# A change to a kernel

A Trainium2 kernel in raw Bass. Each change is traced through the code before it is run; then its result is given, and at the end why.

## The inputs

From the reference program:

~~~python
D_MODEL = 1024
BATCH = 1
SEQ = 1024
DEPTH = 1
DEC_BATCH = 8
DEC_SEQ = 1
PAST_LEN = 8192
PAGE_SIZE = 128
EPS = 1e-6
POOL_GROUPS = 4
POOL_IN = D_MODEL // 2
POOL_GC = POOL_IN // POOL_GROUPS
POOL_OUT_GC = D_MODEL // POOL_GROUPS
POOL_WINDOWS = (2, 4, 8, 16)
POOL_HIST = max(POOL_WINDOWS) - 1
RET_HEADS = 4
RET_DK = D_MODEL // 8
RET_DV = D_MODEL // RET_HEADS
RET_CHUNK = 128
ROPE_BASE = 10000.0
N_GROUPS = 4
EXPERTS_PER_GROUP = 8
N_EXPERTS = N_GROUPS * EXPERTS_PER_GROUP
TOP_K_EXPERT = 2
D_EXPERT = D_MODEL // 4
MOE_BLOCK = 128
QK_W = RET_HEADS * RET_DK
V_W = RET_HEADS * RET_DV
IN_SPLITS = (POOL_IN, POOL_IN + QK_W, POOL_IN + 2 * QK_W, POOL_IN + 2 * QK_W + V_W, POOL_IN + 2 * QK_W + V_W + D_MODEL)
IN_WIDTH = POOL_IN + 2 * QK_W + V_W + 2 * D_MODEL
kernel_name = 'hybrid_pool_retention_hmoe_step'
_drawn_inputs = setup_inputs
def setup_inputs(seed: int = 0) -> dict:
    key = jax.random.key(seed)
    ks = jax.random.split(key, 18)
    def nrm(k, shape, scale):
        return jax.random.normal(k, shape, jnp.float32) * scale
    return {
        'x_prompt': nrm(ks[0], (BATCH, SEQ, D_MODEL), 1.0),
        'x_sample': nrm(ks[1], (DEC_BATCH, DEC_SEQ, D_MODEL), 1.0),
        'state_pool': nrm(ks[2], (DEPTH, DEC_BATCH, POOL_HIST, POOL_IN), 1.0),
        'state_ret': nrm(ks[3], (DEPTH, DEC_BATCH, RET_HEADS, RET_DK, RET_DV), 0.5),
        'g_mix': 1.0 + nrm(ks[4], (DEPTH, D_MODEL), 0.05),
        'w_in': nrm(ks[5], (DEPTH, D_MODEL, IN_WIDTH), D_MODEL ** -0.5),
        'w_pool': nrm(ks[6], (DEPTH, POOL_GROUPS, POOL_GC, POOL_OUT_GC), POOL_GC ** -0.5),
        'pool_scale': 1.0 + nrm(ks[7], (DEPTH, D_MODEL), 0.1),
        'ret_gn': 1.0 + nrm(ks[8], (DEPTH, D_MODEL), 0.05),
        'w_out': nrm(ks[9], (DEPTH, D_MODEL, D_MODEL), D_MODEL ** -0.5),
        'g_ffn': 1.0 + nrm(ks[10], (DEPTH, D_MODEL), 0.05),
        'w_grp': nrm(ks[11], (DEPTH, D_MODEL, N_GROUPS), D_MODEL ** -0.5),
        'w_exp': nrm(ks[12], (DEPTH, D_MODEL, N_GROUPS, EXPERTS_PER_GROUP), D_MODEL ** -0.5),
        'w1': nrm(ks[13], (DEPTH, N_EXPERTS, D_MODEL, D_EXPERT), D_MODEL ** -0.5),
        'w3': nrm(ks[14], (DEPTH, N_EXPERTS, D_MODEL, D_EXPERT), D_MODEL ** -0.5),
        'w2': nrm(ks[15], (DEPTH, N_EXPERTS, D_EXPERT, D_MODEL), D_EXPERT ** -0.5),
        'g_final': 1.0 + nrm(ks[16], (D_MODEL,), 0.05),
    }
def setup_inputs(seed=0):
    import zlib
    import numpy as np
    out = dict(_drawn_inputs(seed))
    spreads = {}
    factors = {}
    for name, (base, spread) in spreads.items():
        noise = np.random.default_rng([zlib.crc32(name.encode()), seed]).standard_normal(out[name].shape)
        drawn = base * np.exp(spread * noise) if base else spread * noise
        out[name] = __import__('jax').numpy.asarray(drawn.astype(out[name].dtype))
    for name, factor in factors.items():
        out[name] = (out[name] * factor).astype(out[name].dtype)
    return out
~~~

## The kernel

This version passes the check below. Parts that the changes do not touch are left out, as marked.

~~~python
from contextlib import ExitStack
import numpy as np
import concourse.bass as bass
from concourse import mybir
F32 = mybir.dt.float32
F32R = mybir.dt.float32r
BF16 = mybir.dt.bfloat16
I32 = mybir.dt.int32
ALU = mybir.AluOpType
ACT = mybir.ActivationFunctionType
AX = mybir.AxisListType.X
P = 128
D = 1024
KT = D // P
SEQ, NB, NTOK = 1024, 8, 1032
NT = 9
CH = SEQ // P
TC = NTOK // 3
H = 4
DV = 256
EPS = 1e-6
HIST = 15
SPAN = HIST + SEQ + 16 * NB
LAST = NTOK - P
Q3 = 96
NE, EPG, FE = 32, 8, 256
SPILL = 16
NBLK = NE + SPILL
SLOTS = 4
# ... lines 30 to 35 stand in the diff
    pos = np.concatenate([np.arange(SEQ), np.full(NB, PAST)]).astype(np.float32)
    ang = (pos[:, None] * freqs[None, :]).astype(np.float32).astype(np.float64)
    cs = np.zeros((P, 2, NTOK), np.float32)
    cs[:half, 0] = cs[half:, 0] = np.cos(ang).T
    cs[:half, 1] = np.sin(ang).T
    cs[half:, 1] = -np.sin(ang).T
    log_g = np.log(1.0 - 2.0 ** (-5.0 - np.arange(H)))
    i = np.arange(P)
    scale = P ** -0.5
# ... lines 45 to 62 left out
    m[:, IOTA:IOTA + SPILL + 4] = np.arange(SPILL + 4)[None, :]
    m[:, PLACE:PLACE + P] = (8 * (i // 64) + i // 4 % 8 + 16 * (i % 4 + 4 * (i // 32 % 2)))[None, :]
    m[:, REV:REV + 8] = 8 - np.arange(8)[None, :]
    m[:, THR:THR + 8] = 128.0 * (np.arange(8)[None, :] + 1)
    tok = np.arange(NT)[None, :] * P + i[:, None]
    m[:, PAIR:PAIR + 2 * NT] = 2 * i[:, None] + np.arange(2 * NT)[None, :] % 2
# ... lines 69 to 75 stand in the diff
THR = REV + 8
PAIR = THR + 8
LIVE = PAIR + 2 * NT
TILE = LIVE + 2 * NT
QMASK = TILE + 2 * NT
KMASK = QMASK + NB * 32
IOTA = KMASK + NB
MISC = IOTA + SPILL + 4
class Region:
    def __init__(self, nc, start, size):
        self.nc, self.at, self.end, self.where = nc, start, start + size, {}
    def place(self, name, shape, dtype):
        t = self.nc.alloc_sbuf_tensor_at(name, list(shape), dtype, offset=self.at)
        self.where[name] = self.at
        self.at += -(-int(np.prod(shape[1:])) * 4 // 32) * 32
        assert self.at <= self.end, (name, self.at - self.end)
        return t
# ... lines 93 to 95 left out
    def do(self, ins):
        ins.then_inc(self.sem, 1)
        self.n += 1
        self.eng.wait_ge(self.sem, self.base + self.n)
        if self.carrier is not None:
            self.eng.sem_inc(self.carrier, 1)
    def round_(self, start, index, per):
        self.base, self.n = start + index * per, 0
def newton_rsqrt(steps, eng, x, y, half, t, rounds=3):
    steps.do(eng.tensor_scalar(half, x, -0.5, None, ALU.mult))
    for r in range(rounds):
# ... lines 107 to 109 left out
        last = eng.tensor_tensor(y, y, t, ALU.mult)
# ... lines 111 to 113 left out
NEWTON = 12
# ... lines 115 to 123 left out
def step_kernel(nc, x_prompt, x_sample, state_pool, state_ret, g_mix, w_in, w_pool, pool_scale, ret_gn,
# ... lines 125 to 133 left out
    with ExitStack() as ctx:
        def sem(name):
            return ctx.enter_context(nc.semaphore(name))
        banks = [ctx.enter_context(nc.psum_tensor(f"bank{i}", [P, 512], F32)) for i in range(8)]
        base = -(-nc.sbuf_base // 32) * 32
        size = (nc.sbuf_top - base) // 32 * 32
        ctx.enter_context(nc.sbuf_tensor("arena", [P, size // 4], F32))
        whole = Region(nc, base, size)
        misc = whole.place("misc", [P, MISC], F32)
        small = whole.place("small", [P, 96], F32)
        bits = whole.place("bits", [P, 32], I32)
        at_hT = whole.at
        hT = [whole.place(n, [P, KT, NTOK], F32R) for n in ("hT_hi", "hT_lo")]
        at_W = whole.at
        wuqk = [whole.place(n, [P, 3, KT, P], F32R) for n in ("wuqk_hi", "wuqk_lo")]
        at_vg = whole.at
        wvg = [whole.place(n, [P, 3, KT, DV], F32R) for n in ("wvg_lo", "wvg_hi")][::-1]
        wvg_raw = nc.alloc_sbuf_tensor_at("wvg_raw", [P, 3, KT, DV], F32, offset=at_vg)
        raw = [whole.place(f"raw{i}", [P, 512], F32) for i in range(3)]
        at_small = whole.at
        ra = Region(nc, at_vg, 2 * 3 * KT * DV * 4)
# ... lines 155 to 157 left out
        rb = Region(nc, at_small, whole.end - at_small)
        cs = rb.place("cs", [P, 2, NTOK], F32)
        hc = rb.place("hc", [P, H, HCW], F32)
        gn_b = rb.place("gn_b", [P, D], F32)
        line = [rb.place(f"line{i}", [P, SPAN + 1], F32) for i in range(3)]
        qT = rb.place("qT", [P, NTOK], F32)
        kT = rb.place("kT", [P, NTOK], F32)
        qx = [rb.place(f"qx{i}", [P, P], F32) for i in range(2)]
# ... lines 166 to 172 stand in the diff
        sgn = [t[:, DV:2 * DV] for t in sg]
        kz = [rb.place(f"kz{i}", [P, P], F32) for i in range(2)]
        scm = [rb.place(f"scm{i}", [P, P], F32) for i in range(2)]
        onorm = rb.place("onorm", [P, DV], F32)
        pgate = rb.place("pgate", [P, DV], F32)
        mixed = [rb.place(f"mixed{i}", [P, DV], F32) for i in range(2)]
        uout = rb.place("uout", [P, 2, P], F32)
# ... lines 180 to 186 stand in the diff
        at_rest = rh.at
        mT = [[rh.place(f"mT_{n}{i}", [P, KT, P], F32R) for n in ("hi", "lo")] for i in range(2)]
        mi = [rh.place(f"mixed_in{i}", [P, D], F32) for i in range(2)]
        rw = Region(nc, at_W, 2 * 3 * KT * (P + DV) * 4)
        wo = [[rw.place(f"wo_{n}{k}", [P, D], F32R) for n in ("hi", "lo")] for k in range(KT)]
        wo_raw = [nc.alloc_sbuf_tensor_at(f"wo_raw{k}", [P, D], F32, offset=rw.where[f"wo_lo{k}"])
# ... lines 193 to 208 left out
        rc.at = max(rc.at, at_small + 4 * (3 * D + 2 * D + 4 * D + 4 * FE + 5 * FE))
# ... lines 210 to 266 left out
        STAT, MEAN, VAR, GUESS, HALF, TMP, NOW, GCOL, EPSC, GFCOL = 48, 54, 55, 56, 57, 58, 60, 72, 80, 84
# ... lines 268 to 274 left out
                                  bias=small[:, EPSC:EPSC + 1])
        def turned(g, k):
            return banks[2 + (KT * g + k) % 6]
        ident = misc[:, IDENT:IDENT + P]
# ... lines 279 to 284 stand in the diff
        rows_in = [sem(f"rows_in{t}") for t in range(NT)]
        raw_in = [sem(f"raw_in{i}") for i in range(3)]
        misc_in = sem("misc_in")
# ... lines 288 to 309 left out
        by_act = {n: sem(n) for n in (
            "sq_done", "h_hi", "w_hi", "u_ev", "hist_ev", "ut_ev", "kz_ev", "v_ev", "sig_done",
            "m_hi", "sq2_done", "h2a_ev", "exp_done", "up_hi", "down_hi", "xT_hi_ev", "sig2_done", "aT_hi_ev",
            "y_ev", "sq3_done",
# ... lines 314 to 320 stand in the diff
        by_pool = {n: sem(n) for n in (
            "sgn_done", "sum_done", "icol_done",
            "parts_ready")}
        by_sp = {n: sem(n) for n in ("head_stored",)}
        S = {**by_pe, **by_act, **by_dve, **by_pool, **by_sp}
# ... lines 326 to 331 left out
        def after(n):
            return max(n, 0) + 1 if isinstance(n, int) else n + 1
# ... lines 334 to 362 left out
        def round_wout_rest(act, ks):
            for k in ks:
                act.wait_ge(wo_in[k - 3], 16)
                act.activation(wo[k][0][:, :], wo_raw[k - 3][:, :], ACT.Copy).then_inc(S["w_hi"], 1)
# ... lines 367 to 373 left out
        def round_wout(act, q):
            act.wait_ge(raw_in[q % 3], slot_count(H, q))
            act.activation(wout_half(q, 0), raw[q % 3][:, :], ACT.Copy).then_inc(S["w_hi"], 1)
# ... lines 377 to 429 left out
        def load_mixed(sp, t):
# ... lines 431 to 434 left out
            if t == CH:
                sp.dma_start(mi[s][0:NB, :], mixed_d[SEQ:NTOK, :]).then_inc(mi_in[s], 16)
            else:
                sp.dma_start(mi[s][:, :], mixed_d[t * P:(t + 1) * P, :]).then_inc(mi_in[s], 16)
        def load_x(sp, t):
# ... lines 440 to 442 left out
            if t == CH:
                sp.dma_start(xr[s][0:NB, :], x_s).then_inc(xr_in[s], 16)
            else:
                sp.dma_start(xr[s][:, :], x_p[t * P:(t + 1) * P, :]).then_inc(xr_in[s], 16)
        def first_loads_c(sp, i):
            if i == 0:
                sp.wait_ge(S["v_mm"], after(9 * H))
# ... lines 450 to 458 left out
        def stage_c_sp(sp):
            sp.wait_ge(S["sum_done"], after(9 * H))
            sp.dma_start(gffn_b[:, :], g_ffn[0:1, :].to_broadcast([P, D])).then_inc(route_in, 16)
# ... lines 462 to 490 left out
            sp.dma_start(gfin_b[:, :], g_final.unsqueeze(0).to_broadcast([P, D])).then_inc(gains_in, 16)
# ... lines 492 to 511 left out
        def stage_c_act(act):
            act.wait_ge(S["v_mm"], after(9 * H))
            round_wout_rest(act, range(3, 4))
            def high(t):
                s = t % 2
                for b in range(2):
                    act.wait_ge(S["ct_mm"], after(2 * t + b + 1))
                    act.wait_ge(S["w_mm"], after(t - 1))
                    act.activation(mT[s][0][:, 4 * b:4 * b + 4, :].rearrange("p k n -> p (k n)"), banks[b][:, :],
                                   ACT.Copy).then_inc(S["m_hi"], 1)
# ... lines 522 to 572 left out
            def y_out_of_psum(b, s2):
# ... lines 574 to 578 left out
                for n in range(2):
                    if end:
                        act.wait_ge(S["down_used"], after(4 * b + 2 * n + 2))
                    act.activation(yb[s2][:, n * 512:(n + 1) * 512], banks[5 + n][:, :], ACT.Identity,
                                   scale=slot_w[:, bass.ds(b, 1)]).then_inc(S["y_ev"], 1)
# ... lines 584 to 647 left out
        def stage_c_pe(pe, last_samples):
            pe.wait_ge(S["sig_done"], after(9 * H))
            def mixed_over(t):
                s = t % 2
                for b in range(2):
# ... lines 653 to 655 left out
                    for j in range(4):
                        mm = pe.transpose(banks[b][:, j * P:(j + 1) * P], mi[s][:, (4 * b + j) * P:(4 * b + j + 1) * P],
                                          ident)
                    mm.then_inc(S["ct_mm"], 1)
            def out_product(t, ks):
# ... lines 661 to 664 left out
                for k in ks:
                    if t == 0:
                        pe.wait_ge(S["w_lo"], after(WOUT0 + (2 * k + 2 if k < 3 else 4 + k)))
                    for xi, wi in ((0, 0), (0, 1), (1, 0)):
                        for n in range(2):
                            mm = pe.matmul(banks[4 - 2 * s + n][:, :], mT[s][xi][:, k, :],
# ... lines 671 to 676 left out
            def x2_over(t, b):
# ... lines 678 to 683 left out
                for j in range(4):
                    k = 4 * b + j
                    mm = pe.transpose(out[:, j * P:(j + 1) * P], x2[:, t, k * P:(k + 1) * P], ident)
                mm.then_inc(S["t2_mm"], 1)
            def router(t):
# ... lines 689 to 694 left out
                for k in range(KT):
                    mm = pe.matmul(banks[7][:, at:at + 36], h2T[t % 2][:, k, :], wr[:, k, :], start=(k == 0),
                                   stop=(k == KT - 1))
                mm.then_inc(S["l_mm"], 1)
            def count(t):
# ... lines 700 to 702 left out
                mm = pe.matmul(banks[7][:, at:at + NE], count_b[:, 0, :], both_b[:, t, :], start=True, stop=(t == 0))
                if t > 0:
                    pe.wait_ge(S["before_done"], after(t))
                    mm = pe.matmul(banks[7][:, at:at + NE], count_b[:, 1, :], before_b[:, t, :], start=False, stop=True)
                mm.then_inc(S["count_mm"], 1)
            def listing(t):
                pe.wait_ge(S["hot_done"], after(t + 1))
                for j in range(2):
                    for a in range(2):
                        mm = pe.matmul(banks[2][:, 0:NE], slot_hot[:, t, j, :], planes[:, t, a, j, :],
# ... lines 713 to 752 left out
            def spill_list():
                pe.wait_ge(S["spill_hot"], after(1))
                for i in range(2 * NT):
                    mm = pe.matmul(banks[0][:, 0:6 * SPILL], ov_hot[:, i, :], ov_planes[:, i, :], start=(i == 0),
                                   stop=(i == 2 * NT - 1))
                mm.then_inc(S["spill_mm"], 1)
            def x_over(b, slot, used):
                pe.wait_ge(xg_in[slot], 16 * used)
                view = xg[slot][:, :].rearrange("p (d k) -> p k d", k=KT)
                for n in range(2):
                    pe.wait_ge(S["xT_lo_ev"], after(2 * (b - 1) + n + 1))
                    for j in range(4):
                        mm = pe.transpose(banks[n][:, j * P:(j + 1) * P], view[:, 4 * n + j, :], ident)
                    mm.then_inc(S["xt2_mm"], 1)
            def up(b, slot, s2, ks=range(KT)):
                pe.wait_ge(S["a_done"], after(b - 1))
                out = banks[2 + s2][:, :].rearrange("p (j f) -> p j f", j=2)
                for k in ks:
# ... lines 771 to 774 left out
                    mm = three(pe, out, [t[:, k, :] for t in xT[s2]], [w13_hi[:, k, :, :], w13_lo[slot][:, :, k, :]],
                               k == 0, k == KT - 1)
                    mm.then_inc(S["up_used"], 1)
            def a_over(b, s2):
# ... lines 779 to 781 left out
                for i in range(2):
                    mm = pe.transpose(banks[4][:, i * P:(i + 1) * P], view[:, i, :], ident)
                mm.then_inc(S["at_mm"], 1)
            def down(b, slot, s2):
                pe.wait_ge(S["aT_lo_ev"], after(b + 1))
                pe.wait_ge(S["y_ev"], after(2 * b))
                for j in range(4):
# ... lines 789 to 791 left out
                    mm = three(pe, banks[5 + q][:, :], [t[:, i, :] for t in aT[s2]],
                               [w2_hi[:, j, :], w2_lo[slot][:, i, q * 512:(q + 1) * 512]], i == 0, i == 1)
                    mm.then_inc(S["down_used"], 1)
            def weight_list():
                pe.wait_ge(S["hot_done"], after(NT + 1))
                for i in range(2 * NT):
                    mm = pe.matmul(banks[7][:, 0:3 * NE], slot_hot[:, i // 2, i % 2, :],
# ... lines 799 to 832 left out
        def stage_c_dve(dve):
            steps = Steps(dve, steps_c)
# ... lines 835 to 969 left out
            def up_low(b, slot, q):
                dve.wait_ge(S["up_hi"], after(UPS * b + q + 1))
                whole_w, hi, lo = up_piece(slot, q)
                dve.tensor_tensor(lo, whole_w, hi, ALU.subtract).then_inc(S["up_lo"], 1)
            def down_low(b, slot, q):
                dve.wait_ge(S["down_hi"], after(DOWNS * b + q + 1))
                whole_w, hi, lo = down_piece(slot, q)
                dve.tensor_tensor(lo, whole_w, hi, ALU.subtract).then_inc(S["down_lo"], 1)
            def x_low(b, s2):
                for n in range(2):
                    dve.wait_ge(S["xT_hi_ev"], after(2 * b + n + 1))
                    hi, lo = (t[:, 4 * n:4 * n + 4, :].rearrange("p k n -> p (k n)") for t in xT[s2])
# ... lines 982 to 987 left out
            def a_low(b, s2):
                dve.wait_ge(S["aT_hi_ev"], after(b + 1))
                hi, lo = (t[:, :, :].rearrange("p i n -> p (i n)") for t in aT[s2])
# ... lines 991 to 1091 left out
        def stage_c_pool(pool):
# ... lines 1093 to 1105 left out
            def gather(b, slot, used, index):
# ... lines 1107 to 1116 left out
                pool.indirect_dma_start(
                    out=xg[slot][:, :], out_offset=None, in_=h2_d,
                    in_offset=bass.IndirectOffsetOnAxis(ap=index[:, :], axis=0),
                    bounds_check=NTOK - 1, oob_is_err=False).then_inc(xg_in[slot], 16)
            def scatter(b, s2, index):
# ... lines 1122 to 1128 left out
                pool.indirect_dma_start(
                    out=sum_d, out_offset=bass.IndirectOffsetOnAxis(ap=index[:, :], axis=0),
                    in_=yb[s2][:, :], in_offset=None,
                    bounds_check=NTOK - 1, oob_is_err=False, compute_op=ALU.add).then_inc(sum_out, 16)
# ... lines 1133 to 1152 left out
        def _(sp):
# ... lines 1154 to 1157 left out
            sp.dma_start(misc[:, 0:P], c_misc[:, 0:P]).then_inc(const_in[0], 16)
# ... lines 1159 to 1171 left out
            sp.dma_start(xall[0:P - NB, CH, :], x_p[LAST:SEQ, :]).then_inc(rows_in[CH], 16)
            sp.dma_start(xall[P - NB:P, CH, :], x_s).then_inc(rows_in[CH], 16)
            sp.dma_start(cs[:, :, :], c_cs).then_inc(const_in[1], 16)
            sp.dma_start(misc[:, P:MISC], c_misc[:, P:MISC]).then_inc(const_in[1], 16)
            sp.dma_start(hc[:, :, :], c_hc).then_inc(const_in[1], 16)
            sp.wait_ge(S["xt_mm"], after(2 * KT))
            for j in range(3):
                col = (1536, 2560, 3584)[j]
                sp.dma_start(wvg_raw[:, j, :, :], w_in[:, :, col:col + DV]).then_inc(wvg_in[j], 16)
            sp.dma_start(gn_b[:, :], ret_gn[0:1, :].to_broadcast([P, D])).then_inc(gains_in, 16)
# ... lines 1182 to 1184 left out
            def store_states(h, g):
                sp.wait_ge(S["s_upd"], after(4 * h + g + 1))
# ... lines 1187 to 1210 left out
            def head(h, first, last):
# ... lines 1212 to 1243 left out
                sp.wait_ge(S["state_new"], after(8 * h + 8))
# ... lines 1245 to 1254 left out
        def round_piece(act, q, h, n):
            if isinstance(h, int) and h == 0 and q >= 6:
# ... lines 1257 to 1260 left out
                act.activation(wvg[0][:, j, k:k + 2, :], wvg_raw[:, j, k:k + 2, :], ACT.Copy).then_inc(S["w_hi"], 1)
# ... lines 1262 to 1267 left out
        def _(act):
            begin(act, by_act)
            act.wait_ge(S["zeroed"], after(1))
# ... lines 1271 to 1276 left out
            def high_group(g, ks):
                at = group_cols(g)
                for k in ks:
                    act.wait_ge(S["xt_mm"], after(KT * g + k + 1))
                    act.activation(hT[0][:, k, at], turned(g, k)[:, 0:at.stop - at.start], ACT.Identity,
                                   scale=small[:, GCOL + k:GCOL + k + 1]).then_inc(S["h_hi"], 1)
# ... lines 1283 to 1302 left out
            def between_u(n):
# ... lines 1304 to 1306 left out
                    square(8)
                    root(6, 9)
                elif n == 1:
# ... lines 1310 to 1315 stand in the diff
                act.wait_ge(S["v_mm"], after(9 * h))
                for n in range(3):
                    if first:
# ... lines 1319 to 1338 left out
                tail = line[0][:, HIST + SEQ:SPAN].rearrange("p (b s) -> p b s", s=16)
                act.activation(tail[:, :, 0:HIST], banks[4][:, 0:NB * HIST].rearrange("p (b s) -> p b s", b=NB),
                               ACT.Copy).then_inc(S["hist_ev"], 1)
                act.wait_ge(S["ut_mm"], after(h + 1))
                act.wait_ge(S["head_stored"], after(h))
                act.activation(uout[:, :, :], banks[5][:, 0:2 * P].rearrange("p (a n) -> p a n", a=2), ACT.Copy)\
# ... lines 1345 to 1358 stand in the diff
                        if not last:
                            round_piece(act, c - 1, h + 1, None)
                        else:
                            round_wout(act, c - 1)
                    act.wait_ge(S["v_mm"], after(9 * h + c + 1))
                    if c < 2:
# ... lines 1365 to 1374 stand in the diff
            head(H - 1, False, True)
            stage_c_act(act)
        @block.tensor
        def _(pe):
            begin(pe, by_pe)
            pe.wait_ge(const_in[0], 32)
            pe.transpose(banks[0][:, 0:KT], gmix[0:KT, :], ident[0:KT, 0:KT]).then_inc(S["g_col_mm"], 1)
            def h_over(g):
                for ks in (range(0, 6), range(6, KT)):
                    for t in range(3 * g, 3 * g + 3) if g < 2 else (CH, 6, 7):
# ... lines 1385 to 1387 left out
                        for k in ks:
                            pe.wait_ge(S["h_lo"], after(KT * g + k - 5))
                            mm = pe.transpose(turned(g, k)[:, at:at + P], xall[:, t, k * P:(k + 1) * P], ident)
                            if t % 3 == 2 if g < 2 else t == 7:
                                mm.then_inc(S["xt_mm"], 1)
            def attend_samples(h, n):
# ... lines 1394 to 1401 stand in the diff
                    for i in range(2):
                        b = 2 * g + i
                        mm = pe.matmul(banks[6][Q3:P, 0:DV], qm[:, b, :], sst[g % 2][:, i, :],
                                       start=(b == 0), stop=(b == NB - 1))
                    mm.then_inc(S["so_mm"], 1)
# ... lines 1407 to 1413 stand in the diff
                    if n == 1:
                        pe.wait_ge(S["o_used"], after(9 * h + 8))
                        pe.matmul(banks[6][Q3:P, DV:2 * DV], ps32[:, :], wp[:, :], start=True, stop=True)
# ... lines 1417 to 1419 left out
            def first_products():
                for i, (j, tc) in enumerate(FIRST):
# ... lines 1422 to 1429 left out
                    for k in range(KT):
                        if tc == 0 and k % 4 == 0:
                            pe.wait_ge(S["w_lo"], after(2 * j + k // 4 + 1))
                        if j == 0:
                            pe.wait_ge(S["h_lo"], after(KT * tc + k + 1))
                        mm = three(pe, out, [w[:, j, k, :] for w in wuqk],
                                   [x[:, k, tc * TC:(tc + 1) * TC] for x in hT], k == 0, k == KT - 1)
                    mm.then_inc(S["uqk_mm"], 1)
                    if i == 6:
                        pe.wait_ge(misc_in, 48)
                        pe.transpose(banks[4][:, 0:NB * HIST], hist[0:NB * HIST, :],
                                     ident[0:NB * HIST, 0:NB * HIST]).then_inc(S["ht_mm"], 1)
            def head(h, first):
                if first:
                    first_products()
                for n in range(9 if not first else 0):
# ... lines 1446 to 1452 stand in the diff
                        pe.wait_ge(S["qk_ev"], after(6 * h + n - 4))
                    if tc == 0:
                        pe.wait_ge(S["w_lo"], after(18 * h + 2 * (j + 1)))
                    out = banks[n % 2][:, 0:TC]
                    for k in range(KT):
                        mm = three(pe, out, [w[:, j, k, :] for w in wuqk],
                                   [x[:, k, tc * TC:(tc + 1) * TC] for x in hT], k == 0, k == KT - 1)
                    mm.then_inc(S["uqk_mm"], 1)
                    if n == 5:
                        pe.wait_ge(misc_in, 48 * h + 48)
                        pe.wait_ge(S["kz_ev"], after(9 * h))
                        pe.transpose(banks[4][:, 0:NB * HIST], hist[0:NB * HIST, :],
                                     ident[0:NB * HIST, 0:NB * HIST]).then_inc(S["ht_mm"], 1)
                pe.wait_ge(S["hist_ev"], after(h + 1))
                pe.wait_ge(S["u_ev"], after(3 * h + 3))
                pe.wait_ge(S["scm_done"], after(8 * h))
                pe.transpose(banks[5][:, 0:P], line[0][:, HIST + SEQ - P:HIST + SEQ], ident)
# ... lines 1470 to 1479 stand in the diff
                    pe.wait_ge(S["scm_done"], after(8 * h + c))
                    pe.matmul(banks[5][:, 0:P], kT[:, at:at + P], qT[:, at:at + P], start=True, stop=True)\
                        .then_inc(S["sc_mm"], 1)
                def project(c):
                    if c == 0:
                        pe.wait_ge(S["w_lo"], after(18 * h + 18))
                    if c >= 2:
                        pe.wait_ge(S["sig_done"], after(9 * h + c - 1))
                        pe.wait_ge(S["v_ev"], after(9 * h + c - 1))
# ... lines 1489 to 1496 stand in the diff
                        for xi, wi in ((0, 0), (0, 1), (1, 0)):
                            first, last = k == 0 and xi + wi == 0, k == KT - 1 and xi == 1
                            g = pe.matmul(gates, x[xi], wvg[wi][:, 1:3, k, :], start=first, stop=last)
                            m = pe.matmul(v[:, 0:DV], x[xi], wvg[wi][:, 0, k, :], start=first, stop=last)
                    g.then_inc(S["g_mm"], 1)
                    m.then_inc(S["v_mm"], 1)
                def attend(c):
                    s = c % 2
                    pe.wait_ge(S["o_used"], after(9 * h + c))
# ... lines 1506 to 1508 left out
                    pe.wait_ge(S["scm_done"], after(8 * h + c + 1))
                    pe.wait_ge(S["v_ev"], after(9 * h + c + 1))
                    o = pe.matmul(banks[6][:, 0:DV], scm[s][:, :], vb[s][:, :], start=True, stop=(c == 0))
                    if c > 0:
                        pe.wait_ge(S["qx_done"], after(7 * h + c))
                        pe.wait_ge(S["state_new"], after(8 * h + c))
                        o = pe.matmul(banks[6][:, 0:DV], qx[s][:, :], state[:, :], start=False, stop=True)
                    o.then_inc(S["o_mm"], 1)
                    pe.wait_ge(S["kz_ev"], after(9 * h + c + 1))
                    pe.wait_ge(S["state_new"], after(8 * h + c))
# ... lines 1519 to 1536 left out
        def low_in_place(dve, q):
            j, k = (q - 6) // 4, 2 * ((q - 6) % 4)
            dve.tensor_tensor(wvg[1][:, j, k:k + 2, :], wvg_raw[:, j, k:k + 2, :], wvg[0][:, j, k:k + 2, :],
                              ALU.subtract).then_inc(S["w_lo"], 1)
        @block.vector
        def _(dve):
            begin(dve, by_dve)
            steps = Steps(dve, steps_dve)
# ... lines 1545 to 1549 left out
            dve.sem_inc(S["zeroed"], 1)
# ... lines 1551 to 1556 left out
            def low_group(g, ks):
                at = group_cols(g)
                for k in ks:
                    dve.wait_ge(S["h_hi"], after(KT * g + k + 1))
                    dve.scalar_tensor_tensor(out=hT[1][:, k, at], in0=turned(g, k)[:, 0:at.stop - at.start],
                                             scalar=small[:, GCOL + k:GCOL + k + 1], in1=hT[0][:, k, at],
                                             op0=ALU.mult, op1=ALU.subtract).then_inc(S["h_lo"], 1)
            def low_first(q):
                dve.wait_ge(S["w_hi"], after(q + 1))
                (low_piece if q < 6 else low_in_place)(dve, q)
# ... lines 1567 to 1572 stand in the diff
            low_first(1)
            low_group(0, range(0, 2))
            for q in range(2, 6):
                low_first(q)
# ... lines 1577 to 1580 left out
            before_heads = steps.n
            def between_qk(n):
                if n == 1:
                    low_group(1, range(KT))
# ... lines 1585 to 1595 stand in the diff
                if c < CH:
                    dve.wait_ge(S["o_mm"], after(8 * h + c + 1))
                else:
                    dve.wait_ge(S["so_mm"], after(4 * h + 4))
                dve.wait_ge(S["sig_done"], after(9 * h + c + 1))
                dve.wait_ge(S["sum_done"], after(9 * h + c))
                o = banks[6][r, 0:DV]
                dve.tensor_tensor(pgate[r, :], banks[6][r, DV:2 * DV], sg[s][r, 0:DV], ALU.mult)\
                    .then_inc(S["pg_ready"], 1)
# ... lines 1605 to 1609 left out
            def finish_rest(h, c):
# ... lines 1611 to 1613 left out
                newton_rsqrt(steps, dve, small[r, VAR:VAR + 1], small[r, GUESS:GUESS + 1], small[r, HALF:HALF + 1],
                             small[r, TMP:TMP + 1]).then_inc(S["rstd_done"], 1)
                dve.wait_ge(S["rstd_done"], after(9 * h + c + 1))
                dve.tensor_scalar(onorm[r, :], o, small[r, MEAN:MEAN + 1], small[r, GUESS:GUESS + 1],
                                  ALU.subtract, ALU.mult).then_inc(S["o_used"], 1)
                dve.wait_ge(S["o_used"], after(9 * h + c + 1))
                dve.wait_ge(S["sgn_done"], after(9 * h + c + 1))
                dve.tensor_tensor(onorm[r, :], onorm[r, :], sgn[s][r], ALU.mult).then_inc(S["on_ready"], 1)
            def tail(h, between):
                n = steps.n
                for g in range(4):
                    dve.wait_ge(S["skv_mm"], after(4 * h + g + 1))
                    dve.wait_ge(ss_in[g % 2], 32 * h + 16 * (g // 2) + 16)
                    dve.scalar_tensor_tensor(
                        out=sst[g % 2][:, :, :], in0=sst[g % 2][:, :, :], scalar=head_col(2),
                        in1=banks[2 + g % 2][:, :].rearrange("p (a n) -> p a n", a=2), op0=ALU.mult, op1=ALU.add)\
                        .then_inc(S["s_upd"], 1)
# ... lines 1631 to 1633 left out
            def head(h, first, last):
# ... lines 1635 to 1643 left out
                dve.wait_ge(S["kz_ev"], after(9 * h))
                dve.wait_ge(S["s_upd"], after(4 * h))
# ... lines 1646 to 1648 left out
                for n in range(3, 9):
# ... lines 1650 to 1661 left out
                    dve.tensor_tensor(dst[:, at], dst[:, at], rot[:, :], ALU.add).then_inc(S["qk_ev"], 1)
# ... lines 1663 to 1665 left out
                dve.tensor_tensor(wp[:, :], wp_raw[:, :], ps_b[:, :], ALU.mult).then_inc(S["wp_ready"], 1)
                def scores(c):
# ... lines 1668 to 1670 left out
                    dve.tensor_tensor(scm[c % 2][:, :], banks[5][:, 0:P], head_tab(h, 0, P), ALU.mult)\
                        .then_inc(S["scm_done"], 1)
# ... lines 1673 to 1675 left out
                def pool_means():
# ... lines 1677 to 1689 left out
                    dve.tensor_copy(ps32[:, 24:32], a[:, HIST + SEQ + HIST:SPAN:16]).then_inc(S["pool_ready"], 1)
                def grow_state(c):
                    dve.wait_ge(S["kv_mm"], after(8 * h + c + 1))
                    if c == 0:
                        dve.wait_ge(S["head_stored"], after(h))
                        ins = dve.tensor_copy(state[:, :], banks[7][:, 0:DV])
                    else:
                        dve.wait_ge(S["state_new"], after(8 * h + c))
                        ins = dve.scalar_tensor_tensor(out=state[:, :], in0=state[:, :], scalar=head_col(1),
                                                       in1=banks[7][:, 0:DV], op0=ALU.mult, op1=ALU.add)
                    ins.then_inc(S["state_new"], 1)
# ... lines 1701 to 1706 stand in the diff
                        dve.wait_ge(S["w_hi"], after(18 * (h + 1) + c))
                        if not last:
                            low_piece(dve, c - 1)
                        else:
# ... lines 1711 to 1722 stand in the diff
                        finish_rest(h, c - 1)
                assert steps.n == per_head, steps.n
            head(0, True, False)
            with dve.Fori(1, H - 1) as h:
# ... lines 1727 to 1737 left out
        def _(pool):
            begin(pool, by_pool)
            pool.wait_ge(gains_in, 16)
            def head(h):
                for c in range(NT + 1):
                    if c < NT:
                        s = c % 2
                        pool.wait_ge(S["sig_done"], after(9 * h + c + 1))
# ... lines 1746 to 1752 left out
                    pool.wait_ge(S["on_ready"], after(9 * h + c1 + 1))
# ... lines 1754 to 1757 left out
                    pool.tensor_tensor(mixed[s][:, :], onorm[:, :], pgate[:, :], ALU.add).then_inc(S["sum_done"], 1)
# ... lines 1759 to 1792 left out
~~~

## The check

Each version is built for the chip and then run in the instruction-level simulator with its race detector on. The run must end, and the outputs must be finite and agree with the reference within bounds. A version can fail by a data race, a semaphore race, a deadlock, NaN or inf, wrong values, a read of memory that it has not written, or a refusal by the build. The simulator fills memory that was never written with NaN and refuses most reads of bytes that still belong to an earlier tile. The race detector takes semaphore waits and drains, with what follows from them, as order. Queue order serves between TensorE's matmuls and transposes, except in the row-tile case below; on another engine it does not order a compute instruction's write after an earlier compute instruction's read, whatever the distance. It also counts as data races, when nothing orders them, two engines on one PSUM bank and 32-partition quadrant, reads included; two matmuls from different row tiles of one tiling mode into one bank and quadrant; and two Pool instructions in which different Q7 cores both read or both write the same 16 partitions, the cores being counted from each operand's start partition. A wait on an engine's compute instruction covers its earlier compute instructions. Most reads of SBUF or PSUM bytes last written under another tensor's name are refused, padding included.

## Change 1, to the kernel above

~~~diff
--- before.py
+++ after.py
@@ -30,6 +30,8 @@
 MAGIC = float(0x5F3759DF)
 PAST = 8192
 HCW = 2 * P + 16 + 8
+HSTEP = 20
+HS = 120 + HSTEP * KT
 def shape_constants():
     half = P // 2
     freqs = (10000.0 ** (-np.arange(half, dtype=np.float64) / half)).astype(np.float32)
@@ -69,7 +71,7 @@
     m[:, TILE:TILE + 2 * NT] = np.arange(2 * NT)[None, :] // 2
     m[:, LIVE:LIVE + 2 * NT] = np.repeat(tok < NTOK, 2, axis=1)
     m[:, QMASK:QMASK + NB * 32] = (np.arange(32)[None, :] == 24 + np.arange(NB)[:, None]).reshape(1, -1)
-    m[:, KMASK:KMASK + NB] = i[:, None] == 120 + np.arange(NB)[None, :]
+    m[:, KMASK:KMASK + NB] = i[:, None] % 32 == 24 + np.arange(NB)[None, :]
     return cs, hc, m
 IDENT, BEFORE, ONES, PLACE = 0, P, 2 * P, 3 * P
 REV = 4 * P
@@ -166,7 +168,8 @@
         state = rb.place("state", [P, DV], F32)
         sst = [rb.place(f"sample_state{i}", [P, 2, DV], F32) for i in range(2)]
         wp = rb.place("wp", [P, DV], F32)
-        wp_raw = rb.place("wp_raw", [P, DV], F32)
+        wp_raw = nc.alloc_sbuf_tensor_at("wp_raw", [P, DV], F32, offset=rb.where["qx0"])
+        hs = rb.place("hs", [P, HS], F32R)
         ps_b = rb.place("ps_b", [P, DV], F32)
         vb = [rb.place(f"v{i}", [P, DV], F32) for i in range(2)]
         sg = [rb.place(f"sg{i}", [P, 2 * DV], F32) for i in range(2)]
@@ -180,7 +183,10 @@
         qm = rb.place("qm", [P, NB, 32], F32)
         ps32 = rb.place("ps32", [P, 32], F32)
         hist = nc.alloc_sbuf_tensor_at("hist", [P, P], F32, offset=rb.where["scm1"])
-        kblk = nc.alloc_sbuf_tensor_at("kblk", [P, NB, P], F32, offset=rb.where["line2"])
+        kblk = nc.alloc_sbuf_tensor_at("kblk", [P, NB, P], F32R, offset=rb.where["line2"])
+        kw = nc.alloc_sbuf_tensor_at("kw", [P, P], F32, offset=rb.where["line2"])
+        ks = nc.alloc_sbuf_tensor_at("ks", [P, P], F32R, offset=rb.where["kz0"])
+        vs = nc.alloc_sbuf_tensor_at("vs", [P, DV], F32R, offset=rb.where["v0"])
         rot = nc.alloc_sbuf_tensor_at("rot", [P, TC], F32, offset=rb.where["line2"])
         rh = Region(nc, at_hT, 2 * KT * NTOK * 4)
         x2 = rh.place("x2", [P, NT, D], F32)
@@ -279,6 +285,9 @@
         HC0 = 2 * P + 16
         def head_tab(h, a, n):
             return hc[:, bass.ds(h, 1), a:a + n].rearrange("p a b -> p (a b)")
+        def sample_cols(which):
+            at = 88 + 32 * which
+            return hs[:, at:at + HSTEP * KT].rearrange("p (k n) -> p k n", k=KT)[:, :, 0:NB]
         def head_col(j):
             return small[:, NOW + j:NOW + j + 1]
         const_in = [sem("const_in_a"), sem("const_in_b")]
@@ -314,7 +323,7 @@
             "root_done", "root2_done", "root3_done")}
         by_dve = {n: sem(n) for n in (
             "zeroed", "normed", "g_col", "now_ready", "h_lo", "w_lo", "qk_ev", "wp_ready", "pool_ready", "scm_done", "qx_done",
-            "state_new", "rstd_done", "o_used", "on_ready", "pg_ready", "kblk_done", "qm_done", "s_upd",
+            "state_new", "rstd_done", "o_used", "on_ready", "pg_ready", "kblk_done", "gates_sum", "s_upd",
             "m_lo", "x2_done", "h2_done", "h2b_ev", "wr_done", "exp_ready", "chosen_done", "before_done",
             "hot_done", "routed", "spill_known", "spill_hot", "spill_built", "up_lo", "down_lo", "xT_lo_ev", "a_done", "aT_lo_ev", "slot_w",
             "y_done")}
@@ -1310,6 +1319,9 @@
                     high_group(1, range(KT))
                 else:
                     high_group(2, range(KT))
+                    act.wait_ge(S["zeroed"], after(2))
+                    act.wait_ge(S["h_hi"], after(3 * KT))
+                    act.activation(sample_cols(0), hT[0][:, :, SEQ:NTOK], ACT.Copy)
                     for q in range(6, 16):
                         round_piece(act, q, 0, q)
             def head(h, first, last):
@@ -1345,14 +1357,16 @@
                     .then_inc(S["ut_ev"], 1)
                 act.wait_ge(S["now_ready"], after(h + 1))
                 for c in range(NT):
-                    lo = 0 if c < CH else Q3
                     act.wait_ge(S["kt_mm"], after(9 * h + c + 1))
                     if c == 0:
                         act.wait_ge(S["kblk_done"], after(h))
                     else:
                         act.wait_ge(S["kv_mm"], after(8 * h + c - 1))
-                    act.activation(kz[c % 2][lo:P, :], banks[4][lo:P, 0:P], ACT.Copy if c == CH else ACT.Identity,
-                                   scale=P ** -0.5 if c == CH else head_col(0)).then_inc(S["kz_ev"], 1)
+                    if c < CH:
+                        act.activation(kz[c % 2][:, :], banks[4][:, 0:P], ACT.Identity, scale=head_col(0))\
+                            .then_inc(S["kz_ev"], 1)
+                    else:
+                        act.activation(ks[:, :], banks[4][:, 0:P], ACT.Copy, scale=P ** -0.5).then_inc(S["kz_ev"], 1)
                     if 1 <= c <= 6:
                         if c == 1:
                             act.wait_ge(S["uqk_mm"], after(9 * h + 9))
@@ -1365,10 +1379,16 @@
                         act.wait_ge(S["so_mm"], after(4 * h))
                     else:
                         act.wait_ge(S["kv_mm"], after(8 * h + c - 1))
-                    act.activation(vb[c % 2][:, :], banks[2 + c % 2][:, 0:DV], ACT.Copy).then_inc(S["v_ev"], 1)
-                    act.wait_ge(S["on_ready"], after(9 * h + c - 1))
-                    act.activation(sg[c % 2][:, :], banks[(9 + c) % 2][:, :], ACT.Sigmoid)\
-                        .then_inc(S["sig_done"], 1)
+                    if c < CH:
+                        act.activation(vb[c % 2][:, :], banks[2 + c % 2][:, 0:DV], ACT.Copy).then_inc(S["v_ev"], 1)
+                        act.wait_ge(S["on_ready"], after(9 * h + c - 1))
+                        act.activation(sg[c % 2][:, :], banks[(9 + c) % 2][:, :], ACT.Sigmoid)\
+                            .then_inc(S["sig_done"], 1)
+                    else:
+                        act.activation(vs[64:P, :], banks[2][64:P, 0:DV], ACT.Copy)
+                        act.activation(vs[32:64, :], banks[2][64:Q3, 0:DV], ACT.Copy).then_inc(S["v_ev"], 1)
+                        act.wait_ge(S["gates_sum"], after(h + 1))
+                        act.activation(sg[0][Q3:P, :], sg[0][Q3:P, :], ACT.Sigmoid).then_inc(S["sig_done"], 1)
             head(0, True, False)
             with act.Fori(1, H - 1) as h:
                 head(h, False, False)
@@ -1394,8 +1414,8 @@
                 def grow(g):
                     pe.wait_ge(S["s_upd"], after(4 * h + g - 1))
                     for i in range(2):
-                        mm = pe.matmul(banks[2 + g % 2][:, i * DV:(i + 1) * DV], kblk[Q3:P, 2 * g + i, :],
-                                       vb[0][Q3:P, :], start=True, stop=True)
+                        mm = pe.matmul(banks[2 + g % 2][:, i * DV:(i + 1) * DV], kblk[:, 2 * g + i, :], vs[:, :],
+                                       start=True, stop=True)
                     mm.then_inc(S["skv_mm"], 1)
                 def read(g):
                     pe.wait_ge(S["s_upd"], after(4 * h + g + 1))
@@ -1407,7 +1427,6 @@
                 if n == 0:
                     pe.wait_ge(S["kblk_done"], after(h + 1))
                     pe.wait_ge(S["v_ev"], after(9 * h + 9))
-                    pe.wait_ge(S["qm_done"], after(h + 1))
                     grow(0)
                     grow(1)
                 elif n <= 4:
@@ -1446,7 +1465,7 @@
                     j, tc = n // 3, n % 3
                     attend_samples(h - 1, n)
                     if n < 2:
-                        pe.wait_ge(S["sig_done"], after(9 * h))
+                        pe.wait_ge(S["sig_done"], after(9 * h - 1 + n))
                     elif n < 5:
                         pe.wait_ge(S["u_ev"], after(3 * h + n - 1))
                     else:
@@ -1470,10 +1489,12 @@
                 pe.transpose(banks[5][:, P:2 * P], line[0][:, HIST + SEQ:SPAN], ident).then_inc(S["ut_mm"], 1)
                 def before(c):
                     pe.wait_ge(S["kz_ev"], after(9 * h + c))
-                    at = c * P if c < CH else LAST
+                    at = c * P
+                    if c == CH:
+                        pe.wait_ge(S["scm_done"], after(8 * h + 8))
+                        pe.transpose(banks[4][:, 0:P], kw[:, :], ident).then_inc(S["kt_mm"], 1)
+                        return
                     pe.transpose(banks[4][:, 0:P], kT[:, at:at + P], ident).then_inc(S["kt_mm"], 1)
-                    if c == CH:
-                        return
                     if c == 0:
                         pe.wait_ge(S["ut_ev"], after(h + 1))
                         pe.wait_ge(S["qk_ev"], after(6 * h + 6))
@@ -1489,8 +1510,19 @@
                     else:
                         pe.wait_ge(S["s_upd"], after(4 * h))
                         pe.wait_ge(S["qk_ev"], after(6 * h + 5 + c))
-                    at = c * P if c < CH else LAST
                     gates, v = banks[(9 + c) % 2], banks[2 + c % 2]
+                    if c == CH:
+                        gates = gates[:, :].rearrange("p (a n) -> p a n", a=2)
+                        for k in range(KT):
+                            x = hs[:, HSTEP * k:HSTEP * k + P]
+                            for wi in range(2):
+                                first, last = k == 0 and wi == 0, k == KT - 1 and wi == 1
+                                g = pe.matmul(gates, x, wvg[wi][:, 1:3, k, :], start=first, stop=last)
+                                m = pe.matmul(v[:, 0:DV], x, wvg[wi][:, 0, k, :], start=first, stop=last)
+                        g.then_inc(S["g_mm"], 1)
+                        m.then_inc(S["v_mm"], 1)
+                        return
+                    at = c * P
                     gates = gates[:, :].rearrange("p (a n) -> p a n", a=2)
                     for k in range(KT):
                         x = [t[:, k, at:at + P] for t in hT]
@@ -1567,6 +1599,7 @@
             dve.wait_ge(S["g_col_mm"], after(1))
             dve.tensor_copy(small[:, GCOL:GCOL + KT], banks[0][:, 0:KT]).then_inc(S["g_col"], 1)
             dve.wait_ge(S["g_col"], after(1))
+            dve.memset(hs[:, :].bitcast(F32), 0.0).then_inc(S["zeroed"], 1)
             normalise(0, 2, 1)
             normalise(2, 3, 2)
             low_first(0)
@@ -1585,11 +1618,13 @@
                     normalise(6, 9, 4)
                 elif n == 2:
                     low_group(2, range(KT))
+                    dve.wait_ge(S["h_lo"], after(3 * KT))
+                    dve.tensor_copy(sample_cols(1), hT[1][:, :, SEQ:NTOK])
                     low_first(6)
                 elif n > 2:
                     for q in ((7, 8, 9), (10, 11, 12, 13, 14, 15), (16, 17))[n - 3]:
                         low_first(q)
-            per_head, per_tail = 165, 5 + NEWTON
+            per_head, per_tail = 167, 5 + NEWTON
             def finish(h, c):
                 r = slice(0 if c < CH else Q3, P)
                 s = c % 2
@@ -1701,6 +1736,9 @@
                 for c in range(NT):
                     if c == 0:
                         pool_means()
+                    if c == CH - 1:
+                        dve.tensor_copy(kw[:, :].rearrange("p (a n) -> p a n", a=4),
+                                        kT[:, NTOK - 32:NTOK].unsqueeze(1).to_broadcast([P, 4, 32]))
                     if c < CH:
                         scores(c)
                     if 1 <= c <= 6:
@@ -1711,12 +1749,19 @@
                             low_wout(dve, c - 1)
                     if c == CH:
                         dve.wait_ge(S["kz_ev"], after(9 * h + 9))
-                        dve.tensor_tensor(kblk[Q3:P, :, :], kz[0][Q3:P, :].unsqueeze(1).to_broadcast([P - Q3, NB, P]),
-                                          misc[Q3:P, KMASK:KMASK + NB].unsqueeze(2).to_broadcast([P - Q3, NB, P]),
-                                          ALU.mult).then_inc(S["kblk_done"], 1)
+                        steps.do(dve.scalar_tensor_tensor(out=ks[32:64, :], in0=banks[4][32:64, 0:P], scalar=P ** -0.5,
+                                                          in1=ks[32:64, :], op0=ALU.mult, op1=ALU.subtract))
+                        dve.tensor_tensor(kblk[:, :, :], ks[:, :].unsqueeze(1).to_broadcast([P, NB, P]),
+                                          misc[:, KMASK:KMASK + NB].unsqueeze(2).to_broadcast([P, NB, P]), ALU.mult)
                         dve.tensor_tensor(qm[:, :, :], qT[:, SEQ:NTOK].unsqueeze(2).to_broadcast([P, NB, 32]),
-                                          misc[:, QMASK:QMASK + NB * 32].rearrange("p (b j) -> p b j", b=NB),
-                                          ALU.mult).then_inc(S["qm_done"], 1)
+                                          misc[:, QMASK:QMASK + NB * 32].rearrange("p (b j) -> p b j", b=NB), ALU.mult)
+                        dve.wait_ge(S["g_mm"], after(9 * h + 9))
+                        steps.do(dve.tensor_copy(sg[0][Q3:P, :], banks[1][64:Q3, :]))
+                        dve.wait_ge(S["v_ev"], after(9 * h + 9))
+                        dve.tensor_tensor(vs[0:32, :], banks[2][64:Q3, 0:DV], vs[64:Q3, :], ALU.subtract)\
+                            .then_inc(S["kblk_done"], 1)
+                        dve.tensor_tensor(sg[0][Q3:P, :], sg[0][Q3:P, :], banks[1][Q3:P, :], ALU.add)\
+                            .then_inc(S["gates_sum"], 1)
                     if c > 0:
                         grow_state(c - 1)
                         finish(h, c - 1)
~~~

### Trace

1. Hunks in order.
 - `HSTEP = 20`, `HS = 280`.
 - `KMASK` becomes `i % 32 == 24 + b`, on all partitions.
 - `wp_raw` moves onto `qx0`/`qx1`; `hs` (1120 B, F32R) is placed.
 - `kblk` becomes F32R; aliases `kw` (line2), `ks` (kz0), `vs` (v0).
 - `sample_cols`; semaphore `qm_done` replaced by `gates_sum`.
 - ACT copies the sample columns of `hT[0]` into `hs`, after `zeroed` 2.
 - ACT at c=8: `ks`, `vs`, in-place sigmoid of `sg[0][Q3:P]`.
 - PE: `grow` contracts 128 rows of `kblk`, `vs`; `qm_done` wait gone; head n<2 waits `sig_done` 9h-1+n; `before(8)` transposes `kw`; `project(8)` uses `hs`.
 - DVE: memset of `hs`, copy of `hT[1]` samples, `per_head` 167, `kw` at c=7, new c=8 block.

2. `hs` layout. hi of k is at 88+20k..95+20k and lo at 120+20k..127+20k. Does any hi meet a lo? A start difference |20d-32| below 8 would be needed; d=1 gives 12 and d=2 gives 8, so none. The window `hs[:, 20k:20k+128]` puts hi in rows 88..95 and lo in rows 120..127. Neighbouring k land elsewhere: hi of k+1 at 108..115, of k-1 at 68..75, lo of k-1 at 100..107. The top window ends at 140+128=268, below 280. So rows 24..31 of quadrants 2 and 3 hold hi and lo products; the others are finite leftovers over zeros.

3. Who writes `hs` first? `dve.memset(hs[:, :].bitcast(F32), 0.0)` increments `zeroed` to 2; the earlier `sem_inc` gave 1, and DVE passes a `g_col` wait between. `after(2)` can only be met by both. ACT waits `h_hi` 24 before reading its own `hT[0]`; DVE waits `h_lo` 24 likewise, and `g_col`-style waits and `normalise` lie between memset and copy. For PE, the ACT copy precedes `v_ev` increments and the DVE copy precedes `qk_ev`/`scm_done` increments that PE waits for before `project(8)`. Covered on both sides. The memset is typed F32 while matmul reads F32R; the tensor itself keeps one name, so no foreign-name read. The Trainium skill does not say whether a builder objects.

4. Space. Before `rb`: misc 866 words, 3488 B; small 384; bits 128; hT 66048; wuqk 24576; wvg 49152; raw 6144: 149920. `rb` now: 8256+4480+4096+14016+8256+1024+1024+4096+1024+1120+1024+2048+4096+1024+1024+1024+1024+2048+1024+1024+128 = 62880. The total is 212800 B against 208 KiB = 212992, the figure the Trainium skill's SBUF page gives as about usable. It fits, narrowly, if the arena base is near zero. The growth is 96 B; the exact base is not printed.

5. `wp_raw` over `qx0`,`qx1` (2×512 B = 1024 B). In a head, DVE reads `wp_raw` for `wp_ready`, then `pool_means` and its waited steps precede qx writes at c>=1. Does the next head's DMA overwrite qx that attend(7) still reads? The DMA and its wait are in left-out lines. One printed hint: `misc_in` counts 48 a head, and `hist`, on `scm1`, is covered by it; `hist` must already wait for attend(7), whose `scm[1]` matmul is in the same group as `qx[1]`. If the three loads share that wait, this is safe. Not decided by a printed line; no fault shown.

6. `kw` at line2. DVE writes it at c=7; earlier uses of line2 (`rot`, pool scratch) are DVE's, covered by later waited steps; the previous head's `kblk` reads are covered by `s_upd` 4h. PE waits `scm_done` 8h+8, given by `scores(7)` after the copy. Can this deadlock? `scores(7)` needs `before(7)`'s product and DVE's iteration 6, that is attend(5) and chunk-5 gates. `before(7)` already has the same form, `scm_done` 8h+7, one chunk earlier. No cycle. `kblk` overwrites `kw` only after `kz_ev` 9h+9, which follows `kt_mm` 9h+9.

7. `ks`. kT columns 1000..1031, four times, give every quadrant samples in rows 24..31. ACT writes all of `ks` after `kv_mm` 8h+7, so chunk 6's reads of kz0 are done. DVE then replaces rows 32..63 by k·scale - hi, with one PSUM input and one SBUF input. `banks[4]` is next written by the hist transpose at n=5 of the next head: `kz_ev` alone would not cover the DVE read, but `attend_samples` at n=0 waits `kblk_done`, a later DVE instruction. Closed.

8. `vs`. Rows 64..127 and 32..63 from ACT, 0..31 from DVE = value minus rounded value. Pairing: quadrant 0 khi·vlo, 1 klo·vhi, 2 khi·vhi, 3 khi·(lo-projection part). With the mask row%32 = 24+b this sums to k·v in three-term precision. All 128 rows of both are written under `vs`/`kblk`. ACT's earlier reads of bank 2 are ordered by DVE's `v_ev` 9h+9 wait, and `grow` waits `kblk_done` and `v_ev`.

9. `qm_done` removed: `qm` is written before the `vs` subtraction whose `kblk_done` PE awaits, so it is covered.

10. Gates. PE's c=8 writes bank 1 and bank 2. DVE waits `g_mm`, copies quadrant 2 of bank 1 to `sg[0][Q3:P]`, waits through `steps.do`, adds quadrant 3, increments `gates_sum`; ACT then applies Sigmoid. Old readers of `sg[0]` are chunk 6's, issued in DVE iteration 7; the `ks` step waited before the copy covers them, and `sgn_done` had been awaited. The dropped ACT `on_ready` wait is subsumed by `gates_sum`.

11. Is c=8 a cycle? DVE waits `kz_ev`, `g_mm`, `v_ev`. ACT needs `kt_mm`, `v_mm`, `kv_mm` 8h+7 for them; PE needs `sig_done`, `v_ev` 9h+7, and at most attend(7), which wants `o_used` 9h+7 and `state_new` 8h+7, both from iteration 7. Nothing needs DVE's iteration 8 before `gates_sum`.

12. Next head: n=0 writes bank 0, last read by chunk 7's sigmoid: `sig_done` 9h-1. n=1 writes bank 1: `sig_done` 9h, which follows `gates_sum` and both DVE reads. Correct counts. c=0 of the next head reuses v0 after `so_mm` 4h and kz0 after `kblk_done`.

13. Step count: two new `steps.do`, 165+2 = 167. New partition starts 0, 32, 64, 96 with counts 32, 64 or 128; no DVE instruction has two SBUF inputs in different quadrants.

14. Weighing: values, order and counts all close in print. The riskiest new access is the `wp_raw` load over qx, closed only indirectly through `hist` sharing `misc_in`; the narrow space margin and the F32 memset come next. None is shown to fail, so the forecast is a pass.

Verdict before the run: it passes the check (chance of passing: 73 in 100).

### Result

The version passed the check. It also gave the right result on a Trainium2 chip.

## Why change 1 passed

A near version was refused by the build:

~~~text
AssertionError: matmul: the stationary operand (lhsT) lowers to [[16512, 128], [8256, 2], [1, 32]], which must be a [K, M] pattern with exactly one free dimension (got 3 dims including the partition dim); slice or rearrange lhsT so its free dims merge (the compiler back end: "RHS AP can only have one free dimension")
  line 1388, in step_kernel: @block.tensor
  line 1553, in _: head(0, True)
  line 1550, in head: project(c)
  line 1512, in project: g = pe.matmul(gates, x, wvg[wi][:, 1:3, k, :], start=first, stop=last)
~~~

From that version to this one (the hunks that bear on the fault; 3 others are left out):

~~~diff
--- before.py
+++ after.py
@@ -31,4 +31,6 @@
 PAST = 8192
 HCW = 2 * P + 16 + 8
+HSTEP = 20
+HS = 120 + HSTEP * KT
 def shape_constants():
     half = P // 2
@@ -144,6 +146,5 @@
         bits = whole.place("bits", [P, 32], I32)
         at_hT = whole.at
-        hT_both = whole.place("hT_both", [P, 2, KT, NTOK], F32R)
-        hT = [hT_both[:, i, :, :] for i in range(2)]
+        hT = [whole.place(n, [P, KT, NTOK], F32R) for n in ("hT_hi", "hT_lo")]
         at_W = whole.at
         wuqk = [whole.place(n, [P, 3, KT, P], F32R) for n in ("wuqk_hi", "wuqk_lo")]
@@ -168,5 +169,6 @@
         sst = [rb.place(f"sample_state{i}", [P, 2, DV], F32) for i in range(2)]
         wp = rb.place("wp", [P, DV], F32)
-        wp_raw = rb.place("wp_raw", [P, DV], F32)
+        wp_raw = nc.alloc_sbuf_tensor_at("wp_raw", [P, DV], F32, offset=rb.where["qx0"])
+        hs = rb.place("hs", [P, HS], F32R)
         ps_b = rb.place("ps_b", [P, DV], F32)
         vb = [rb.place(f"v{i}", [P, DV], F32) for i in range(2)]
@@ -283,4 +286,7 @@
         def head_tab(h, a, n):
             return hc[:, bass.ds(h, 1), a:a + n].rearrange("p a b -> p (a b)")
+        def sample_cols(which):
+            at = 88 + 32 * which
+            return hs[:, at:at + HSTEP * KT].rearrange("p (k n) -> p k n", k=KT)[:, :, 0:NB]
         def head_col(j):
             return small[:, NOW + j:NOW + j + 1]
@@ -1314,4 +1320,7 @@
                 else:
                     high_group(2, range(KT))
+                    act.wait_ge(S["zeroed"], after(2))
+                    act.wait_ge(S["h_hi"], after(3 * KT))
+                    act.activation(sample_cols(0), hT[0][:, :, SEQ:NTOK], ACT.Copy)
                     for q in range(6, 16):
                         round_piece(act, q, 0, q)
@@ -1505,11 +1513,11 @@
                     gates, v = banks[(9 + c) % 2], banks[2 + c % 2]
                     if c == CH:
-                        gates = gates[64:P, :].rearrange("p (a n) -> p a n", a=2)
+                        gates = gates[:, :].rearrange("p (a n) -> p a n", a=2)
                         for k in range(KT):
-                            x = hT_both[:, :, k, NTOK - 32:NTOK]
+                            x = hs[:, HSTEP * k:HSTEP * k + P]
                             for wi in range(2):
                                 first, last = k == 0 and wi == 0, k == KT - 1 and wi == 1
                                 g = pe.matmul(gates, x, wvg[wi][:, 1:3, k, :], start=first, stop=last)
-                                m = pe.matmul(v[64:P, 0:DV], x, wvg[wi][:, 0, k, :], start=first, stop=last)
+                                m = pe.matmul(v[:, 0:DV], x, wvg[wi][:, 0, k, :], start=first, stop=last)
                         g.then_inc(S["g_mm"], 1)
                         m.then_inc(S["v_mm"], 1)
@@ -1592,4 +1600,5 @@
             dve.tensor_copy(small[:, GCOL:GCOL + KT], banks[0][:, 0:KT]).then_inc(S["g_col"], 1)
             dve.wait_ge(S["g_col"], after(1))
+            dve.memset(hs[:, :].bitcast(F32), 0.0).then_inc(S["zeroed"], 1)
             normalise(0, 2, 1)
             normalise(2, 3, 2)
@@ -1610,9 +1619,11 @@
                 elif n == 2:
                     low_group(2, range(KT))
+                    dve.wait_ge(S["h_lo"], after(3 * KT))
+                    dve.tensor_copy(sample_cols(1), hT[1][:, :, SEQ:NTOK])
                     low_first(6)
                 elif n > 2:
                     for q in ((7, 8, 9), (10, 11, 12, 13, 14, 15), (16, 17))[n - 3]:
                         low_first(q)
-            per_head, per_tail = 168, 5 + NEWTON
+            per_head, per_tail = 167, 5 + NEWTON
             def finish(h, c):
                 r = slice(0 if c < CH else Q3, P)
~~~

The change could most easily have broken at PE's stationary operand in `project(8)`, which must feed the hi and lo sample columns into one matmul.

The near version took `x = hT_both[:, :, k, NTOK - 32:NTOK]`. `hT_both` has a row of 2·8·1032 = 16512 elements and a hi-to-lo step of 8256, so 32 columns lower to `[[16512, 128], [8256, 2], [1, 32]]`, the pattern in the message. The rule, from the message, is that lhsT must be `[K, M]` with exactly one free dimension.

This version copies the sample columns into `hs` and passes `x = hs[:, HSTEP * k:HSTEP * k + P]`, one contiguous run of 128. Placement also works: `sample_cols` starts at 88 and 120 and steps by 20, so window k puts hi in rows 88..95 and lo in rows 120..127. The nearest hi and lo blocks start 8 apart and are 8 wide, so none overlap, and the last window ends at 268 of 280. `dve.memset(hs[:, :].bitcast(F32), 0.0)` writes the gaps first, and `act.wait_ge(S["zeroed"], after(2))` orders ACT's copy after it. Rows other than 24..31 of a quadrant are masked to zero by `KMASK` in `kblk`.

The build stopped the near version, so its other choices were not run.

The trace in hindsight. The forecast was right. Step 14's "values, order and counts all close in print" overstates: step 5 had found the order of the `wp_raw` load not decided by a printed line. Step 2 decided most of it: the window rows, spacing and 268 of 280 recount correctly. But no step checked that lhsT may have only one free dimension, the rule the near version met. Recounted: 149920 + 62880 = 212800 B, just under about 208 KiB, growth 96 B; 165 + 2 = 167. Step 5 rested on left-out lines: it inferred the `wp_raw` load's order from `hist` sharing `misc_in`. Step 4 assumed an arena base near zero. The pass settles, for this build and simulator run, that the space fits, the F32 memset of `hs` is accepted, and the race detector found nothing on `qx0`.

To carry over. When a change packs two tensors' columns into one matmul's stationary operand, lower the slice by hand and check that it has exactly one free dimension; if a packed copy replaces it, check which rows each piece lands in and who writes the gaps.
